# A change to a kernel

A Trainium2 kernel in Tile for eight cores. Each change is traced through the code before it is run; then its result is given, and at the end why.

## The inputs

From the reference program:

~~~python
D_MODEL = 1024
BATCH = 1
SEQ = 512
DEPTH = 2
POOL_WINDOWS = (2, 4, 8, 16)
N_POOL_GROUPS = len(POOL_WINDOWS)
POOL_WIDTH = D_MODEL
POOL_GROUP = POOL_WIDTH // N_POOL_GROUPS
SSD_EXPAND = 2
SSD_INNER = SSD_EXPAND * D_MODEL
SSD_HEAD_DIM = 64
SSD_HEADS = SSD_INNER // SSD_HEAD_DIM
SSD_GROUPS = 4
SSD_HEADS_PER_GROUP = SSD_HEADS // SSD_GROUPS
SSD_STATE = 128
SSD_CONV = 5
SSD_CHUNK = 128
SSD_CONV_CH = SSD_INNER + 2 * SSD_GROUPS * SSD_STATE
N_BRANCHES = 2
D_FF = 2816
FFN_CONV = 3
ALPHA = (2 * DEPTH) ** 0.25
BETA = (8 * DEPTH) ** -0.25
LN_EPS = 1e-5
RMS_EPS = 1e-5
IN_SPLITS = (POOL_WIDTH, POOL_WIDTH + SSD_INNER, POOL_WIDTH + SSD_INNER + SSD_CONV_CH,
             POOL_WIDTH + SSD_INNER + SSD_CONV_CH + 2 * SSD_HEADS)
IN_COLS = IN_SPLITS[-1] + N_BRANCHES * D_MODEL
kernel_name = 'hybrid_pool_ssd_convffn_encoder'
_drawn_inputs = setup_float32
def setup_float32(seed: int = 0) -> dict:
    key = jax.random.key(0)
    ks = jax.random.split(key, 21)
    nrm = lambda k, shp, sc: jax.random.normal(k, shp, jnp.float32) * sc
    L = DEPTH
    dt0 = jnp.exp(jax.random.uniform(ks[8], (L, 2, SSD_HEADS), jnp.float32,
                                     np.log(1e-3), np.log(1e-1)))
    return {
        'x': nrm(ks[0], (BATCH, SEQ, D_MODEL), 1.0),
        'w_in': nrm(ks[1], (L, D_MODEL, IN_COLS), D_MODEL ** -0.5),
        'pool_w': nrm(ks[2], (L, N_POOL_GROUPS, POOL_GROUP, POOL_GROUP), POOL_GROUP ** -0.5),
        'pool_scale': 1.0 + nrm(ks[3], (L, POOL_WIDTH), 0.02),
        'ssd_conv_w': nrm(ks[4], (L, SSD_CONV, SSD_CONV_CH), SSD_CONV ** -0.5),
        'ssd_conv_b': nrm(ks[5], (L, SSD_CONV_CH), 0.02),
        'a_log': jnp.log(jax.random.uniform(ks[6], (L, 2, SSD_HEADS), jnp.float32, 1.0, 16.0)),
        'dt_bias': dt0 + jnp.log(-jnp.expm1(-dt0)),
        'd_skip': 1.0 + nrm(ks[7], (L, SSD_HEADS), 0.02),
        'ssd_norm_g': 1.0 + nrm(ks[9], (L, SSD_INNER), 0.02),
        'w_ssd_proj': nrm(ks[10], (L, SSD_INNER, D_MODEL), SSD_INNER ** -0.5),
        'w_out': nrm(ks[11], (L, D_MODEL, D_MODEL), BETA * D_MODEL ** -0.5),
        'ln1_g': 1.0 + nrm(ks[12], (L, D_MODEL), 0.02),
        'ln1_b': nrm(ks[13], (L, D_MODEL), 0.02),
        'w_up': nrm(ks[14], (L, D_MODEL, 2 * D_FF), D_MODEL ** -0.5),
        'ffn_conv_w': nrm(ks[15], (L, FFN_CONV, 2 * D_FF), FFN_CONV ** -0.5),
        'ffn_conv_b': nrm(ks[16], (L, 2 * D_FF), 0.02),
        'w_down': nrm(ks[17], (L, D_FF, D_MODEL), BETA * D_FF ** -0.5),
        'ln2_g': 1.0 + nrm(ks[18], (L, D_MODEL), 0.02),
        'ln2_b': nrm(ks[19], (L, D_MODEL), 0.02),
    }
def setup_float32(seed=0):
    import zlib
    import numpy as np
    out = dict(_drawn_inputs(seed))
    spreads = {}
    factors = {'pool_scale': 8.0,
     'ssd_conv_b': 6.519,
     'd_skip': 8.0,
     'ssd_norm_g': 8.0,
     'ffn_conv_b': 6.077}
    for name, (base, spread) in spreads.items():
        noise = np.random.default_rng([zlib.crc32(name.encode()), seed]).standard_normal(out[name].shape)
        drawn = base * np.exp(spread * noise) if base else spread * noise
        out[name] = __import__('jax').numpy.asarray(drawn.astype(out[name].dtype))
    for name, factor in factors.items():
        out[name] = (out[name] * factor).astype(out[name].dtype)
    return out
def setup_inputs():
    return {k: jnp.asarray(v).astype(jnp.bfloat16) for k, v in setup_float32(0).items()}
~~~

## The kernel

This version passes the check below. Parts that the changes do not touch are left out, as marked.

~~~python
import numpy as np
import ml_dtypes
import concourse.bass as bass
from contextlib import ExitStack
from concourse import mybir
BF = mybir.dt.bfloat16
F32 = mybir.dt.float32
AF = mybir.ActivationFunctionType
OP = mybir.AluOpType
GROUPS = [list(range(8))]
L = 2
D = 1024
ALPHA = (2 * L) ** 0.25
EPS = 1e-5
FT = [(0, 128), (128, 128), (256, 96)]
MID = 240
HALF = ((0, 240), (240, 512))
SHARD = (30, 34)
AXES = ("core_a", "core_b", "hbm")
def input_shard_spec():
    return {
        "pool_w": (None, ("core_a", "core_b"), None, "hbm"),
        "pool_scale": (None, AXES),
        "a_log": (None, None, AXES),
        "dt_bias": (None, None, AXES),
        "d_skip": (None, AXES),
        "w_down": (None, AXES, None),
    }
# ... lines 29 to 44 left out
def _consts():
    k = np.arange(128)
    ident = np.eye(128)
    tf = (k[:, None] <= k[None, :]).astype(np.float32)
    tb = (k[:, None] >= k[None, :]).astype(np.float32)
    sf = (k[:, None] > k[None, :]).astype(np.float32)
    sb = (k[:, None] < k[None, :]).astype(np.float32)
    o1 = np.ones((128, 128))
    return np.concatenate([ident, tf, tb, sf, sb, o1, o1 / 1024.0, o1 / 512.0], axis=1).astype(ml_dtypes.bfloat16)
A_CW, A_CWB = 0, 10
A_CB, A_CBB = 15, 17
A_PS = 18
NA = 19
B_NG = 0
# ... lines 59 to 61 left out
NB = 72
def kernel(tc, ins, outs):
# ... lines 64 to 67 left out
    V, S, G, T, SP = nc.vector, nc.scalar, nc.gpsimd, nc.tensor, nc.sync
    with ExitStack() as es:
        cp = es.enter_context(tc.sbuf_pool(name="const", bufs=1))
        wp = es.enter_context(tc.sbuf_pool(name="wts", bufs=1))
        ap = es.enter_context(tc.sbuf_pool(name="acts", bufs=1))
        tp = es.enter_context(tc.sbuf_pool(name="tmp", bufs=2))
        pmm = es.enter_context(tc.psum_pool(name="pmm", bufs=2))
        pw = es.enter_context(tc.psum_pool(name="pw", bufs=2))
        py = es.enter_context(tc.psum_pool(name="py", bufs=1))
        psm = es.enter_context(tc.psum_pool(name="psm", bufs=1))
        pf = es.enter_context(tc.psum_pool(name="pf", bufs=1))
        def mmp(shape, dt=F32, name="mmp"):
            return pmm.tile(shape, dt, name=name, tag="mm")
        def wps(shape, dt=F32, name="wps"):
            return pw.tile(shape, dt, name=name, tag="w")
        def sps(shape, dt=F32, name="sps"):
            return psm.tile(shape, dt, name=name, tag="s")
        def fps_(shape, dt=F32, name="fil"):
            return pf.tile(shape, dt, name=name, tag="f")
        def yps(t, shape, name):
            return py.tile(shape, F32, name=name, tag=f"y{t}")
        x_tok = ap.tile([128, 4, D], BF, name="x_tok", tag="bl")
        cst = cp.tile([128, 8, 128], BF, name="cst")
        S.dma_start(out=cst[:, 0, :], in_=ctab[:, 0:128])
        for i in range(4):
            (S if i == 1 else SP).dma_start(out=x_tok[:, i, :], in_=ins["x"][0, 128 * i : 128 * i + 128, :])
        pid = nc.partition_id()
        grp = pid // 2
        ident, tf, tb, sf, sb, ones1, onesD, onesG = [cst[:, i, :] for i in range(8)]
        tri = (tf, tb)
        strict = (sf, sb)
        eps = cp.tile([128, 1], F32, name="eps")
        junk = cp.tile([128, 1], F32, name="junk")
        V.memset(eps[:], EPS)
        dtb = cp.tile([128, L, 8], BF, name="dtb")
        alg = cp.tile([128, L, 8], BF, name="alg")
        S.dma_start(out=dtb[:], in_=ins["dt_bias"][:, :, :].rearrange("l d h -> (l d h)").partition_broadcast(128))
        S.dma_start(out=alg[:], in_=ins["a_log"][:, :, :].rearrange("l d h -> (l d h)").partition_broadcast(128))
        S.activation(junk[:], eps[:], AF.Exp)
        wsrc = cp.tile([128, 256], BF, name="wsrc")
        V.memset(wsrc[:], 0.0)
        wt = fps_([128, 256], name="warm")
        for _ in range(13):
            T.matmul(wt[:], wsrc[:, 0:128], wsrc[:], start=True, stop=True)
        rowsA = cp.tile([NA, L, 128], BF, name="rowsA")
        rowsB = cp.tile([NB, L, 128], BF, name="rowsB")
        V.memset(rowsB[:], 0.0)
        dsr = cp.tile([128, L * 4], BF, name="dsr")
        dcol = cp.tile([128, L, 2], F32, name="dcol")
        cw, cb_ = ins["ssd_conv_w"], ins["ssd_conv_b"]
        c0 = pid * 256
        cB = 2048 + pid * 128
        def load_early_rows():
            G.dma_start(out=rowsA[A_CWB : A_CWB + 5, :, :], in_=cw[:, :, bass.ds(cB, 128)].rearrange("l k c -> k l c"))
            G.dma_start(out=rowsA[A_CBB : A_CBB + 1, :, :], in_=cb_[:, bass.ds(cB, 128)].unsqueeze(0))
            for t in range(2):
                G.dma_start(
                    out=rowsA[A_CW + 5 * t : A_CW + 5 * t + 5, :, :],
                    in_=cw[:, :, bass.ds(c0 + 128 * t, 128)].rearrange("l k c -> k l c"),
                )
            G.dma_start(
                out=rowsA[A_CB : A_CB + 2, :, :], in_=cb_[:, bass.ds(c0, 256)].rearrange("l (k c) -> k l c", c=128)
            )
        def finish_rows():
            dv = dsr[:].rearrange("p (l h) -> p l h", l=L)
            V.tensor_copy(dcol[0:64, :, :], dv[0:64, :, 0:4:2])
            V.tensor_copy(dcol[64:128, :, :], dv[64:128, :, 1:4:2])
        def load_small():
            SP.dma_start(out=rowsA[A_PS : A_PS + 1, :, :], in_=ins["pool_scale"][:, :].unsqueeze(0))
            SP.dma_start(out=cst[:, 1:8, :], in_=ctab[:, 128:1024].rearrange("p (n c) -> p n c", n=7))
            SP.dma_start(out=dsr[:], in_=ins["d_skip"][:, :].rearrange("l h -> (l h)").partition_broadcast(128))
        ptb = cp.tile([128, 4, 144], BF, name="ptb")
        def load_late_rows():
            for gv in range(2):
                fo_ = pid * 352 + 2816 * gv
                fw, fb = ins["ffn_conv_w"], ins["ffn_conv_b"]
                for j in range(2):
# ... lines 145 to 154 left out
        def fw_row(gv, j):
            return B_FW + 6 * gv + 3 * j if j < 2 else B_FW2 + 3 * gv
        def fb_row(gv, j):
            return B_FB + 2 * gv + j if j < 2 else B_FB2 + gv
        colsA = cp.tile([128, L, NA], F32, name="colsA")
        colsB = cp.tile([128, L, NB], F32, name="colsB")
        nega = cp.tile([128, L, 8], F32, name="nega")
        w_in = ins["w_in"]
        def alloc_in(l):
            return dict(
                dt=wp.tile([128, 8, 64], BF, name=f"wdt{l}", tag="wdt"),
                B=wp.tile([128, 8, 128], BF, name=f"wB{l}", tag="wB"),
                xs=wp.tile([128, 8, 256], BF, name=f"wxs{l}", tag="wxs"),
                z=wp.tile([128, 8, 256], BF, name=f"wz{l}", tag="wz"),
                p=wp.tile([128, 8, 128], BF, name=f"wpl{l}", tag="wpl"),
                g0=wp.tile([128, 8, 128], BF, name=f"wg0{l}", tag="wg0"),
                g1=wp.tile([128, 8, 128], BF, name=f"wg1{l}", tag="wg1"),
                pm=wp.tile([128, 2, 128], BF, name=f"wpm{l}", tag="wpm"),
            )
        def load_norm_rows():
            SP.dma_start(out=rowsB[B_NG : B_NG + 16, :, :], in_=ins["ssd_norm_g"][:, :].rearrange("l (k c) -> k l c", c=128))
            for r, n in ((B_L1G, "ln1_g"), (B_L1B, "ln1_b"), (B_L2G, "ln2_g"), (B_L2B, "ln2_b")):
                SP.dma_start(out=rowsB[r : r + 8, :, :], in_=ins[n][:, :].rearrange("l (k c) -> k l c", c=128))
        def load_in(l, w):
            def ld(k, off, n):
                return SP.dma_start(out=w[k][:], in_=w_in[l, :, bass.ds(off, n)].rearrange("(k p) c -> p k c", p=128))
            r = [
                SP.dma_start(out=w["dt"][:], in_=w_in[l, :, 6144:6208].rearrange("(k p) c -> p k c", p=128)),
                ld("B", 3072 + cB, 128),
            ]
            if l == 0:
                load_small()
            r += [ld("xs", 3072 + c0, 256), ld("z", 1024 + c0, 256)]
            if l == 0:
                load_norm_rows()
            return r + [
                ld("p", pid * 128, 128),
                ld("g1", 7232 + pid * 128, 128),
                ld("g0", 6208 + pid * 128, 128),
                SP.dma_start(out=w["pm"][:], in_=ins["pool_w"][l, 0, :, :].rearrange("(k p) c -> p k c", p=128)),
            ]
        def load_ssd(l):
            ws = wp.tile([128, 16, D], BF, name=f"wssd{l}", tag="wssd")
            r = []
            for q in range(8):
                r.append(
                    SP.dma_start(
                        out=ws[:, 4 * (q % 4) : 4 * (q % 4) + 4, 512 * (q // 4) : 512 * (q // 4) + 512],
                        in_=ins["w_ssd_proj"][
                            l, 512 * (q % 4) : 512 * (q % 4) + 512, 512 * (q // 4) : 512 * (q // 4) + 512
                        ].rearrange("(k p) c -> p k c", p=128),
                    )
                )
            return ws, r
        def load_out(l):
            wo = wp.tile([128, 8, D], BF, name=f"wout{l}", tag="wout")
            r = []
            for q in range(4):
                r.append(
                    SP.dma_start(
                        out=wo[:, 2 * q : 2 * q + 2, :],
                        in_=ins["w_out"][l, 256 * q : 256 * q + 256, :].rearrange("(k p) c -> p k c", p=128),
                    )
                )
            return wo, r
        def load_ffn(l):
            wu = wp.tile([128, 2, 8, 352], BF, name=f"wup{l}", tag="wup")
            wd = wp.tile([128, 3, D], BF, name=f"wdn{l}", tag="wdn")
            r = []
            for gv in range(2):
                r.append(
                    SP.dma_start(
                        out=wu[:, gv, :, :],
                        in_=ins["w_up"][l, :, bass.ds(pid * 352 + 2816 * gv, 352)].rearrange("(k p) c -> p k c", p=128),
                    )
                )
# ... lines 231 to 233 left out
        def gate(loads, inst):
            for ld in loads:
                tc.add_manual_dep(
                    ld.ins,
                    inst.ins.name,
                    mybir.DependencyInfo(mybir.DependencyClass.Sync, mybir.DependencyReason.DATA),
                    reason="meter",
                )
        win = alloc_in(0)
        load_early_rows()
        load_late_rows()
        l_in = load_in(0, win)
        l_pt = SP.dma_start(out=ptb[:], in_=ptab[bass.ds(pid, 1), :, :].rearrange("o p (n c) -> (o p) n c", n=4))
        wssd, ls = load_ssd(0)
        wout, lo_ = load_out(0)
        pend, pend2, pend3, pend4 = ls[1:5], ls[5:7], ls[7:8] + lo_[0:3], lo_[3:4]
        def new_xT(nm):
            return ap.tile([128, 8, 512], BF, name=nm, tag="xT")
        xT = new_xT("xTi")
        for i in range(4):
            for q in range(2):
                ps = (wps if q else mmp)([128, 4, 128], BF, name="xtp")
                for d in range(4):
                    T.transpose(ps[:, d, :], x_tok[:, i, 512 * q + 128 * d : 512 * q + 128 * d + 128], ident)
                if q == 0:
                    V.tensor_copy(xT[:, 4 * q : 4 * q + 4, 128 * i : 128 * i + 128], ps[:])
                else:
                    last_xcp = S.copy(xT[:, 4 * q : 4 * q + 4, 128 * i : 128 * i + 128], ps[:])
        def order(inst, a):
            tc.add_manual_dep(
                inst.ins, a.ins.name,
                mybir.DependencyInfo(mybir.DependencyClass.NoSync, mybir.DependencyReason.DATA), reason="act table order",
            )
        def slice_x(nm, parts):
            n = sum(p[1] for p in parts)
            t = ap.tile([128, 8, n], BF, name=nm, tag=f"xo{n}")
            o = 0
            for base, w in parts:
                i = V.tensor_copy(t[:, :, o : o + w], xT[:, :, bass.ds(base + pid * w, w)])
                o += w
            return t, i
# ... lines 275 to 280 left out
        for l in range(L):
            ps = wps([128, NA], BF, name="rowsT")
            rowsT.append(T.transpose(ps[:], rowsA[:, l, :], ident[0:NA, 0:NA]))
            V.tensor_scalar(colsA[:, l, 0:A_PS], ps[:, 0:A_PS], 0.5, None, OP.mult)
            V.tensor_copy(colsA[:, l, A_PS:NA], ps[:, A_PS:NA])
        def late_cols(after_pe, after_v):
            for l in range(L):
                ps = (fps_ if l else sps)([128, NB], BF, name="rowsT2")
                order(T.transpose(ps[:], rowsB[:, l, :], ident[0:NB, 0:NB]), after_pe)
                order(V.tensor_copy(colsB[:, l, :], ps[:]), after_v)
        def expand_ln(l, after):
            lnx = ap.tile([128, 4, 8, 64], BF, name=f"lnx{l}", tag="lnx")
            for n, r in enumerate((B_L1G, B_L1B, B_L2G, B_L2B)):
                order(G.tensor_copy(lnx[:, n, :, :], colsB[:, l, r : r + 8].unsqueeze(2).to_broadcast([128, 8, 64])), after)
            return lnx
        def expand_ng(l, after):
            ngx = ap.tile([128, 2, 8, 64], BF, name=f"ngx{l}", tag="ngx")
            for t in range(2):
                order(
                    G.tensor_copy(
                        ngx[:, t, :, :], colsB[:, l, B_NG + t : B_NG + 16 : 2].unsqueeze(2).to_broadcast([128, 8, 64])
                    ),
                    after,
                )
            return ngx
        def cA(l, r):
            return colsA[:, l, r : r + 1]
        def cB_(l, r, w=128):
            return colsB[0:w, l, r : r + 1]
        def rhs_x(d):
            return xT[:, d, :]
        def in_half(ps, w, k0, h):
            lo, hi = HALF[h]
            first = None
            for d in range(8):
                last = T.matmul(
                    ps[:, lo:hi], w[:, d, k0 : k0 + 128], xT[:, d, lo:hi], start=(h == 0 and d == 0), stop=(d == 7),
                    skip_group_check=True,
                )
                first = first or last
            return first, last
        def in_tile(w, k0, nm, alloc=mmp):
            ps = alloc([128, 512], name=nm)
            first, _ = in_half(ps, w, k0, 0)
            in_half(ps, w, k0, 1)
            return ps, first
        def table(func, *after):
            inst = S.activation(junk[:], eps[:], func)
            for a in after:
                order(inst, a)
            return inst
        def build_diags(l, eng, after, after_all):
            dgc = ap.tile([128, 10, 128], BF, name=f"dgc{l}", tag="dgc")
            for n, w in enumerate((A_CWB, A_CW + 5)):
                for k in range(5):
                    col = w + k
                    e = eng or V
                    i = e.tensor_scalar(dgc[:, 5 * n + k, :], ident, colsA[:, l, col : col + 1], None, OP.mult)
                    if after is not None and (n or after_all):
                        order(i, after)
            return dgc
        th_x = [None]
        def silu_from_half(xh, dst, eng=None):
            th = tp.tile([128, 512], F32, name="th", tag="cacc", bufs=4)
            th_x[0] = S.activation(th[:], xh, AF.Tanh)
            return (eng or V).scalar_tensor_tensor(dst, th[:], 1.0, xh, OP.add, OP.mult)
        last_cv = [None]
        cum_l = [None]
        cur = [0]
        def conv_pe(ps, n, pc, dst, br, mid=None):
            cin = tp.tile([128, 512], BF, name="cin", tag="cin", bufs=3)
            ci = S.copy(cin[:], ps[:])
            for k in (2, 0, 1, 3, 4):
                sft = k - 2
                a, b = ((-sft, 512), (0, 512 + sft)) if sft < 0 else ((0, 512 - sft), (sft, 512))
                last_cv[0] = T.matmul(
                    pc[:, a[0] : a[1]], dgc[:, 5 * n + k, :], cin[:, b[0] : b[1]], start=(k == 2), stop=(k == 4),
                    skip_group_check=True,
                )
            th = tp.tile([128, 512], F32, name="th", tag="cacc", bufs=4)
            th_x[0] = S.activation(th[:], pc[:], AF.Tanh, bias=cA(cur[0], br))
            if mid is not None:
                mid()
            pb = tp.tile([128, 512], F32, name="pb", tag="cacc", bufs=4)
            pb_i = S.activation(pb[:], pc[:], AF.Identity, bias=cA(cur[0], br))
            order(pb_i, th_x[0])
            si = V.scalar_tensor_tensor(dst, th[:], 1.0, pb[:], OP.add, OP.mult)
            return ci, si
        acc_i = [None]
        def conv_head(l, ps, wr, br):
            acc = tp.tile([128, 512], F32, name="cacc", tag="cacc", bufs=4)
            acc_i[0] = S.activation(acc[:], ps[:], AF.Identity, bias=cA(l, br), scale=cA(l, wr + 2))
            return acc
        def conv_taps(l, ps, acc, wr):
            for k in (0, 1, 3, 4):
                sft = k - 2
                a, b = ((-sft, 512), (0, 512 + sft)) if sft < 0 else ((0, 512 - sft), (sft, 512))
                V.scalar_tensor_tensor(
                    acc[:, a[0] : a[1]], ps[:, b[0] : b[1]], cA(l, wr + k), acc[:, a[0] : a[1]], OP.mult, OP.add
                )
        def warm(t, n):
            wt = fps_([128, 256], name="warm")
            for _ in range(n):
                T.matmul(wt[:], ident, t[:].rearrange("p d c -> p (d c)"), start=True, stop=True)
        ln_i = [None]
        filled = [None]
        mu_l = [None]
        def fill(spec, key, after):
            if not isinstance(spec, dict) or not spec.get(key):
                return None
            wt = yps(1, [128, 256], "warm")
            for _ in range(spec[key]):
                after_, after = after, T.matmul(wt[:], ident, wsrc[:], start=True, stop=True)
                order(after, after_)
            filled[0] = after
            return after
        def layer_norm(*a):
            return run_out(ln_stages(*a))
        def run_out(gen):
            try:
                while True:
                    next(gen)
            except StopIteration as e:
                return e.value
# ... lines 405 to 407 left out
        def ln_stages(which, n, srcs, xo, lnx, splits, sfx, nwarm, last):
            gx, bx = lnx[:, 2 * which, :, 0:n], lnx[:, 2 * which + 1, :, 0:n]
            def tl(nm):
                return tp.tile([128, 8, n], BF, name=nm, tag=nm + sfx, bufs=1)
# ... lines 412 to 415 left out
            for (a, b), src in zip(ds, srcs):
                rb_i = V.scalar_tensor_tensor(rb[:, a:b, :], xo[:, a:b, :], ALPHA, src, OP.mult, OP.add)
                if sfx in ("m1", "m2"):
                    order(rb_i, last_rb[0])
# ... lines 420 to 447 left out
            sd = tp.tile([128, n], F32, name="sd", tag="sd" + sfx, bufs=1)
# ... lines 449 to 452 left out
            rs = tp.tile([128, n], F32, name="rs", tag="rs" + sfx, bufs=1)
            xn = ap.tile([128, 8, n], BF, name="xn", tag="xn" + sfx)
            for a, b in splits:
# ... lines 456 to 458 left out
                )
                ln_i[0] = V.tensor_tensor(xn[:, :, a:b], cg[:, :, a:b], bx[:, :, a:b], OP.add)
                if sfx == "a":
                    order(ln_i[0], last_rb[0])
            return xn
        def allgather(xT, pieces):
            with tc.collective(
                replica_groups=GROUPS, shared_outs=[xT[:, :, lo:hi] for lo, hi, _ in pieces], sems=len(pieces)
            ) as cc:
                for k, (lo, hi, src) in enumerate(pieces):
                    i = cc.remote_dma_broadcast_einops(
                        xT[:, :, lo:hi], src, remote_sem=cc.sems[k], repeat="R p d f -> S p d (R f)"
                    )
                    cc.wait_inc(cc.sems[k], i, acquire=[xT[:, :, lo:hi]])
                return cc.last_trigger
        last_send = [None]
        def pair_gather(src, nm):
            al = (ap if nm == "bcA" else wp).tile([128, 8, 512], BF, name=nm, tag="agb" if nm == "bcA" else "wup")
            with tc.collective(replica_groups=GROUPS, shared_outs=[al[:]], sems=1) as cc:
                i = cc.remote_dma_broadcast_einops(al[:], src[:], remote_sem=cc.sems[0], repeat="R p f -> S p R f")
                cc.wait_inc(cc.sems[0], i, acquire=[al[:]])
            last_send[0] = cc.last_trigger
            return al
        ex = ap.tile([128, 16, 4], F32, name="ex", tag="ex")
        V.memset(ex[:], 0.0)
        for l in range(L):
# ... lines 485 to 487 left out
            def dt_tile(i):
                for d in range(8):
                    m = T.matmul(
                        dps[:, i, :], xT[:, d, 128 * i : 128 * i + 128], win["dt"][:, d, :],
                        start=(d == 0 and i == 0), stop=(d == 7), skip_group_check=True,
                    )
                return m
            psB = fps_([128, 512], name="psB")
            psX = [mmp([128, 512], name=f"psX{t}") for t in range(2)]
            if l == 0:
                for i in range(4):
                    last_dps = dt_tile(i)
                first_mm, _ = in_half(psB, win["B"], 0, 0)
                _, b = in_half(psB, win["B"], 0, 1)
                order(first_mm, last_dps)
                for i in rowsT:
                    order(i, first_mm)
                for t in range(2):
                    for h in range(2):
                        f, b2 = in_half(psX[t], win["xs"], 128 * t, h)
                        order(f, b)
                        b = b2
                acc0 = conv_head(l, psX[0], A_CW, A_CB)
            else:
                dt_tile(0)
                _, b = in_half(psB, win["B"], 0, 0)
                for t in range(2):
                    _, a = in_half(psX[t], win["xs"], 128 * t, 0)
                for i in range(1, 4):
                    last_dps = dt_tile(i)
                for t in range(2):
                    f, b = in_half(psX[t], win["xs"], 128 * t, 1)
                    if t == 0:
                        order(f, last_dps)
                f, b2 = in_half(psB, win["B"], 0, 1)
                order(f, b)
                acc0 = conv_head(l, psX[0], A_CW, A_CB)
            du = tp.tile([128, 4, 2, 4], F32, name="du", tag="du")
            for dr in range(2):
                du_i = V.tensor_tensor(
                    du[:, :, dr, :],
                    dps[:, :, bass.ds(pid * 4 + 32 * dr, 4)],
                    dtb[:, l, 4 * dr : 4 * dr + 4].unsqueeze(1).to_broadcast([128, 4, 4]),
                    OP.add,
                )
            dtv = tp.tile([128, 4, 2, 4], F32, name="dtv", tag="dtv")
            sp = S.activation(dtv[:], du[:], AF.Softplus)
            exp_ld = table(AF.Exp, sp)
            adt = ap.tile([128, 4, 2, 4], BF, name="adt", tag="adt")
# ... lines 537 to 549 left out
            cumS = tp.tile([128, 4, 4, 4], F32, name="cumS", tag="cumS")
# ... lines 551 to 553 left out
            V.tensor_tensor(ex[:, 4:15:5, :], tob[:, 1:4, :], ab[:, 1:4, :], OP.subtract)
            V.tensor_tensor(ex[:, 2:8:5, :], ex[:, 1:7:5, :], tof[:, 1:3, :], OP.add)
            V.tensor_tensor(ex[:, 8:14:5, :], ex[:, 9:15:5, :], tob[:, 1:3, :], OP.add)
            V.tensor_tensor(ex[:, 3:4, :], ex[:, 2:3, :], tof[:, 2:3, :], OP.add)
            V.tensor_tensor(ex[:, 12:13, :], ex[:, 13:14, :], tob[:, 1:2, :], OP.add)
            fac = tp.tile([128, 16, 4], F32, name="fac", tag="fac")
            S.activation(fac[:], ex[:], AF.Exp)
# ... lines 561 to 570 left out
            own = ap.tile([128, 512], BF, name="own", tag="own")
            xsT = [ap.tile([128, 512], BF, name=f"xsT{n}", tag=f"xsT{n}") for n in range(2)]
            bl = ap.tile([128, 4, 2, 4, 128], BF, name="bl", tag="bl")
# ... lines 574 to 582 left out
            adx = ap.tile([128, 6, 4, 64], BF, name="adx", tag="adx")
# ... lines 584 to 589 left out
            def conv_b():
                return conv_pe(psB, 0, yps(0, [128, 512], "cpsB"), own[:], A_CBB)
            def conv_x(acc):
                conv_taps(l, psX[0], acc, A_CW)
                if l == 0:
                    return conv_x1(lambda: silu_from_half(acc[:], xsT[0][:]))
                r = conv_x1()
                silu_from_half(acc[:], xsT[0][:])
                return r
            def conv_x1(mid=None):
                return conv_pe(psX[1], 1, wps([128, 512], name="cpsX"), xsT[1][:], A_CB + 1, mid)
            if l == 0:
# ... lines 602 to 605 left out
                order(acc_i[0], exp_ld)
                gate(pend, own_i)
            else:
                c1, xs1_i = conv_x(acc0)
# ... lines 610 to 613 left out
                order(exp_ld, ci)
                gate(pend, last_dps)
                gate(pend1, own_i)
            al = pair_gather(own, "bcA")
            def bc(n, sl):
                return al[:, bass.ds(grp + 4 * n, 1), sl].rearrange("p o f -> p (o f)")
            zs = ap.tile([128, 2, 512], BF, name="zs", tag="zs")
            psZ = [mmp([128, 512], name=f"psZ{t}") for t in range(2)]
            def z_half(t, h, after):
                f, last = in_half(psZ[t], win["z"], 128 * t, h)
                if after is not None:
                    order(f, after)
                return last
            zsi = []
            zsi_t = [None]
            def z_fin(t):
                th = tp.tile([128, 512], F32, name="th", tag="cacc", bufs=4)
                zt = S.activation(th[:], psZ[t][:], AF.Tanh, scale=0.5)
                order(zt, th_x[0])
                zsi_t[0] = zt
                zsi.append(V.scalar_tensor_tensor(zs[:, t, :], th[:], 1.0, psZ[t][:], OP.add, OP.mult))
            mz = z_half(0, 1, z_half(0, 0, last_cv[0]))
            z_fin(0)
            if l == 0:
                mz = z_half(1, 0, mz)
            tokx = ap.tile([128, 4, 256], BF, name="tokx", tag="tokx")
            tokB = ap.tile([128, 4, 128], BF, name="tokB", tag="tokB")
            xv = [ap.tile([128, 4, 4, 64], BF, name=f"xv{c}", tag=f"xv{c}") for c in range(4)]
            xb = [ap.tile([128, 4, 64], BF, name=f"xb{c}", tag=f"xb{c}") for c in range(4)]
# ... lines 643 to 669 left out
            Wd = ap.tile([128, 4, 4, 128], BF, name="Wd", tag="Wd")
            def decay(c, after):
                wp_ = wps([128, 4, 128], name="wdec")
                for h in range(4):
                    for dr in range(2):
                        m = T.matmul(
                            wp_[:, h, :], bl[:, c, dr, h, :], tri[dr], start=(h == 0 and dr == 0),
                            stop=(h == 3 and dr == 1), skip_group_check=True,
                        )
                        if h == 0 and dr == 0:
                            order(m, after)
                S.activation(Wd[:, c, :, :], wp_[:], AF.Exp)
                return m
# ... lines 683 to 685 left out
            ef = ap.tile([128, 2, 2, 512], BF, name="ef", tag="ef")
            ef_m = [None, None]
            def ef_mm(dr, after):
                c_lo, c_hi = (1, 4) if dr == 0 else (0, 3)
                for t in range(2):
                    ep = (mmp if dr else fps_ if t else sps)([128, 512], name="efp")
                    for c in range(c_lo, c_hi):
# ... lines 693 to 696 left out
                        )
                        order(mm, after)
                    ef_m[0] = mm
                    ef_m[1] = S.activation(ef[:, dr, t, 128 * c_lo : 128 * c_hi], ep[:, 128 * c_lo : 128 * c_hi], AF.Exp)
# ... lines 701 to 712 left out
            psP = yps(1, [128, 512], "psP")
            f, _ = in_half(psP, win["p"], 0, 0)
            order(f, m)
            _, m = in_half(psP, win["p"], 0, 1)
            uo = ap.tile([128, 512], BF, name="uo", tag="own")
            uo_i = S.copy(uo[:], psP[:])
            ul = pair_gather(uo, "plA")
            gate(pend2, uo_i)
            H = [ap.tile([128, 2, 256], BF, name=f"H{j}", tag=f"H{j}") for j in range(4)]
            m_wd = m
# ... lines 723 to 736 left out
            sc = ap.tile([128, 2, 4, 128], BF, name="sc", tag="sc")
            for dr in range(2):
                V.tensor_tensor(sc[:, dr, :, :], scp[:], tri[dr].unsqueeze(1).to_broadcast([128, 4, 128]), OP.mult)
            MT = ap.tile([128, 2, 4, 4, 128], BF, name="MT", tag="bl")
# ... lines 741 to 751 left out
            dg = tp.tile([128, 2, 128], BF, name="dg", tag="dg")
# ... lines 753 to 758 left out
            yo = ap.tile([128, 2, 2, 512], BF, name="yo", tag="adx")
            vv = [ap.tile([128, 512], BF, name=f"vv{t}", tag=f"vv{t}") for t in range(2)]
            vT = [ap.tile([128, 8, 64], BF, name=f"vT{t}", tag=f"vT{t}") for t in range(2)]
# ... lines 762 to 783 left out
                            order(ym, last_yf)
            for t in range(2):
                for dr in range(2):
                    fs = slice(128, 512) if dr == 0 else slice(0, 384)
                    last_yi = T.matmul(yt[t][:, fs], ident, yo[:, dr, t, fs], start=False, stop=(dr == 1), skip_group_check=True)
                last_vv = V.scalar_tensor_tensor(vv[t][:], yt[t][:], 0.5, zs[:, t, :], OP.mult, OP.mult)
            with tc.collective(replica_groups=GROUPS, shared_outs=[t[:] for t in vT], sems=2) as cc:
                for t in range(2):
                    i = cc.remote_dma_broadcast_einops(
                        vT[t][:].rearrange("p r (h f) -> p r h f", h=2), vv[t][:], remote_sem=cc.sems[t],
                        rearrange="R p (h S f) -> S p R h f", sizes={"h": 2, "f": 32}
                    )
                    cc.wait_inc(cc.sems[t], i, acquire=[vT[t][:]])
                vT_send = cc.last_trigger
            gs = ap.tile([128, 2, 512], BF, name="gs", tag="gs")
            sq_t = table(AF.Sqrt, H_i, ef_m[1], zsi_t[0])
            psG = [mmp([128, 512], name=f"psG{n}") for n in range(2)]
            def gate_half(n, k, h, after):
                f, b = in_half(psG[n], win[k], 0, h)
                order(f, after)
                return b
            def gate_fin(n, after):
                g = gs[:, 0, :] if n == 0 else tp.tile([128, 512], BF, name="g0s", tag="g0s", bufs=1)[:]
                ti = S.activation(g, psG[n][:], AF.Sigmoid)
                order(ti, after)
                return g, ti
            m = gate_half(1, "g0", 0, last_yi)
            qps = fps_([128, 4, 128], name="qps")
            for i in range(4):
                for t in range(2):
                    mq = T.matmul(
                        qps[:, i, :], ul[:, bass.ds(grp * 2 + t, 1), 128 * i : 128 * i + 128].rearrange("p o f -> p (o f)"),
                        win["pm"][:, t, :], start=(t == 0), stop=(t == 1),
                    )
                    order(mq, m)
            q = tp.tile([128, 4, 128], BF, name="q", tag="q", bufs=1)
            q_i = S.copy(q[:], qps[:])
            gate(pend3, q_i)
            m = gate_half(1, "g0", 1, mq)
            vg = tp.tile([128, 2, 8, 64], BF, name="vg", tag="vg", bufs=1)
            sqv = []
            for t in range(2):
                s2 = ap.tile([128, 8, 64], BF, name="sqv", tag=f"vv{t}")
                sq_i = V.tensor_tensor(s2[:], vT[t][:], vT[t][:], OP.mult)
                sqv.append(s2)
            for t in range(2):
                vg_i = V.tensor_tensor(vg[:, t, :, :], vT[t][:], ngx[:, t, :, :], OP.mult)
                order(vg_i, sq_i)
            ssq = sps([128, 4, 64], name="ssq")
            for t in range(2):
                for j in range(2):
                    mm = T.matmul(
                        ssq[:], onesG, sqv[t][:, j:8:2, :], start=(t == 0 and j == 0), stop=(t == 1 and j == 1)
                    )
                    order(mm, m)
            sd4 = tp.tile([128, 4, 64], F32, name="sd4", tag="sd4", bufs=1)
            sd_i = S.activation(sd4[:], ssq[:], AF.Sqrt, bias=eps[:])
            order(sd_i, q_i)
            pps = fps_([128, 512], name="pps")
            for i in range(4):
                mp = T.matmul(
                    pps[:, 128 * i : 128 * i + 128], q[:, i, :], ptb[:, i, 8:136], start=(i == 0), stop=False,
                    skip_group_check=True,
                )
                order(mp, mm)
            for i in range(4):
                if i > 0:
                    mp = T.matmul(
                        pps[:, 128 * i - 8 : 128 * i], q[:, i, :], ptb[:, i, 0:8], start=False, stop=True, skip_group_check=True
                    )
                if i < 3:
                    mp = T.matmul(
                        pps[:, 128 * i + 128 : 128 * i + 136], q[:, i, :], ptb[:, i, 136:144], start=False, stop=True,
                        skip_group_check=True,
                    )
            m = gate_half(0, "g1", 0, mp)
            m = gate_half(0, "g1", 1, m)
            g0s, t1 = gate_fin(1, sd_i)
            pp = tp.tile([128, 512], BF, name="pp", tag="pp", bufs=1)
            pp_i = S.activation(pp[:], pps[:], AF.Copy, scale=cA(l, A_PS))
            order(pp_i, t1)
            _, t0 = gate_fin(0, pp_i)
            gs_i = t0
            vs = tp.tile([128, 2, 8, 64], BF, name="vs", tag="vs", bufs=1)
            rsn = tp.tile([128, 4, 64], F32, name="rsn", tag="rsn", bufs=1)
            last_vl = [vg_i]
            def chain(inst):
                order(inst, last_vl[0])
                last_vl[0] = inst
            for g in range(5):
                if g < 4:
                    chain(V.reciprocal(rsn[:, g, :], sd4[:, g, :]))
                if g > 0:
                    p = g - 1
                    chain(
                        V.tensor_tensor(
                            vs[:, :, 2 * p : 2 * p + 2, :], vg[:, :, 2 * p : 2 * p + 2, :],
                            rsn[:, p, :].unsqueeze(1).unsqueeze(1).to_broadcast([128, 2, 2, 64]), OP.mult,
                        )
                    )
            gs_fin = V.tensor_tensor(gs[:, 1, :], pp[:], g0s, OP.mult)
            chain(gs_fin)
            gate(pend4, gs_fin)
            gT = ap.tile([128, 8, 2, 64], BF, name="gT", tag="gT")
            with tc.collective(replica_groups=GROUPS, shared_outs=[gT[:]], sems=1) as cc:
                (r,) = cc.sems
                i = cc.remote_dma_broadcast_einops(gT[:].rearrange("p r k (h f) -> p r k h f", h=2), gs[:], remote_sem=r, rearrange="R p k (h S f) -> S p R k h f", sizes={"h": 2, "f": 32})
                cc.wait_inc(r, i, acquire=[gT[:]])
            table(AF.Sqrt, t0)
            mg = [tp.tile([128, 4, 64], BF, name=f"mg{q}", tag=f"mg{q}", bufs=1) for q in range(2)]
            mg_a = None
            for q2 in range(2):
                so = yps(q2, [128, 4, 64], f"so{q2}")
                for g in range(4):
                    for kk in range(4):
                        k = 4 * g + kk
                        for d in range(4):
                            mm = T.matmul(
                                so[:, d, :], wssd[:, k, 512 * q2 + 128 * d : 512 * q2 + 128 * d + 128],
                                vs[:, kk % 2, 2 * g + kk // 2, :],
                                start=(k == 0 and d == 0), stop=(k == 15), skip_group_check=True,
                            )
                            order(mm, m)
                m = mm
                mg_i = V.tensor_tensor(mg[q2][:], so[:], gT[:, 4 * q2 : 4 * q2 + 4, 0, :], OP.mult)
                if q2:
                    order(mg_i, mg_a)
                else:
                    mg_f = mg_i
                mg_a = V.tensor_tensor(mg[q2][:], mg[q2][:], gT[:, 4 * q2 : 4 * q2 + 4, 1, :], OP.add)
            mix = [mmp([128, 4, 64], name=f"mix{q}") for q in range(2)]
            for kh in range(2):
                for q in range(2):
                    for k in range(4 * kh, 4 * kh + 4):
                        for d in range(4):
                            mm = T.matmul(
                                mix[q][:, d, :], wout[:, k, 512 * q + 128 * d : 512 * q + 128 * d + 128], mg[kh][:, k % 4, :],
                                start=(k == 0 and d == 0), stop=(k == 7), skip_group_check=True,
                            )
                            order(mm, m)
                    m = mm
            wup, wdn, lf = load_ffn(l)
            gate(lf[0:2], mg_f)
            parts = ((0, 16), (16, 16), (32, 32))
            lg = [
# ... lines 929 to 936 left out
            xA = [ap.tile([128, 8, 128], BF, name=f"xA{g}", tag=("tokx", "sc")[g]) for g in range(2)]
            dst = [xA[0][:], xA[1][:], xT[:, :, 256:512]]
            hT = [ap.tile([128, 512], BF, name=f"hT{j}", tag=f"xv{j}") for j in range(3)]
# ... lines 940 to 964 left out
            def conv(j, h):
# ... lines 966 to 968 left out
                for gv in range(2):
                    ps = pu[j][gv]
                    acc = tp.tile([128, 272], F32, name="facc", tag="facc", bufs=6)
                    rr = fw_row(gv, j)
                    S.activation(
                        acc[:w, 0 : b - a], ps[:w, a:b], AF.Identity, bias=cB_(l, fb_row(gv, j), w), scale=cB_(l, rr + 1, w)
                    )
                    s0 = 1 if h == 0 else 0
                    V.scalar_tensor_tensor(
                        acc[:w, s0 : b - a], ps[:w, a + s0 - 1 : b - 1], cB_(l, rr, w), acc[:w, s0 : b - a], OP.mult, OP.add
                    )
                    e0 = 1 if h == 1 else 0
                    V.scalar_tensor_tensor(
                        acc[:w, 0 : b - a - e0], ps[:w, a + 1 : b + 1 - e0], cB_(l, rr + 2, w), acc[:w, 0 : b - a - e0],
                        OP.mult, OP.add,
                    )
                    accs.append(acc)
                ge = tp.tile([128, 272], F32, name="ge", tag="facc", bufs=6)
# ... lines 987 to 989 left out
            with tc.collective(replica_groups=GROUPS, shared_outs=dst, sems=3) as cc:
                xn = []
                def send_ln(k):
                    xn.append(run_out(lg[k]))
                    i = cc.remote_dma_broadcast_einops(
                        dst[k], xn[k][:], remote_sem=cc.sems[k], repeat="R p d f -> S p d (R f)",
                    )
                    cc.wait_inc(cc.sems[k], i, acquire=[dst[k]])
# ... lines 998 to 1007 left out
                ag_send = cc.last_trigger
            gate(lf[2:4], ln_i[0])
            for g in range(2):
                G.tensor_copy(
# ... lines 1012 to 1028 left out
            dn = [
                ap.tile([128, 8, 240], BF, name="dnA", tag="adx"),
                ap.tile([128, 8, 272], BF, name="dnB", tag="bl"),
            ]
            rc = [
                ap.tile([128, 8, 8, 30], BF, name="rcA", tag="Wd"),
                ap.tile([128, 8, 8, 34], BF, name="rcB", tag="agb"),
            ]
            def send_dn(cc, h, p):
                dst = rc[h][:, :, 4 * p : 4 * p + 4, :]
                i = cc.remote_dma_broadcast_einops(
                    dst, dn[h][:, 4 * p : 4 * p + 4, :], remote_sem=cc.sems[2 * h + p], rearrange="R p d (S f) -> S p R d f"
                )
                cc.wait_inc(cc.sems[2 * h + p], i, acquire=[dst])
# ... lines 1043 to 1075 left out
            with tc.collective(replica_groups=GROUPS, shared_outs=xch, sems=4) as cc:
# ... lines 1077 to 1080 left out
                if l + 1 < L:
                    nxt = alloc_in(l + 1)
                    gate(load_in(l + 1, nxt), g00)
                for q in range(2):
                    tl = {}
# ... lines 1086 to 1119 left out
            else:
                fa = [
                    wp.tile([SHARD[h], 8, 1024], BF, name=f"fa{h}", tag=("wout", "wssd")[h]) for h in range(2)
                ]
                pieces = [fa[0][:], fa[1][:, :, 0:512], fa[1][:, :, 512:1024]]
                def send_out(cc, h):
                    n = SHARD[h]
                    w = 8 // (h + 1)
                    for p in range(h + 1):
                        fo = ap.tile([n, w, 128], BF, name=f"fo{h}{p}", tag=("ef", "adx", "own")[h + p])
# ... lines 1130 to 1161 left out
                for h in range(2):
                    lo, hi = HALF[h]
                    w = 1024 // (h + 1)
                    for p in range(h + 1):
                        od = SP.dma_start(
                            out=out[0, lo:hi, w * p : w * p + w].rearrange("(r p) f -> p r f", p=SHARD[h]),
                            in_=fa[h][:, :, w * p : w * p + w],
                        )
                        if h == 0:
                            gate([od], fo_i)
            if l + 1 < L:
                for h in range(2):
                    lo, hi = HALF[h]
                    allgather(nxT, [(lo, hi, xn[h][:])])
            if l + 1 < L:
                xT = nxT
                win = nxt
                wssd, ls = load_ssd(l + 1)
                wout, lo_ = load_out(l + 1)
                gate(ls[0:1], dn_i)
                pend, pend1, pend2, pend3, pend4 = ls[1:6], ls[6:8], lo_[0:1], lo_[1:4], []
                dgc = nxt_dgc
~~~

## The check

Each version is built for the chip and then run in the instruction-level simulator with its race detector on. The run must end, and the outputs must be finite and agree with the reference within bounds. A version can fail by a data race, a semaphore race, a deadlock, NaN or inf, wrong values, a read of memory that it has not written, or a refusal by the build. The simulator fills memory that was never written with NaN and refuses most reads of bytes that still belong to an earlier tile. Tile gives a tile its slot at its first write; tiles of one tag take their slots in the order in which the code first writes them, while other ready work may be reordered; a deadlock over slots is found when the kernel is built.

## Change 1, to the kernel above

~~~diff
--- before.py
+++ after.py
@@ -167,8 +167,7 @@
                 xs=wp.tile([128, 8, 256], BF, name=f"wxs{l}", tag="wxs"),
                 z=wp.tile([128, 8, 256], BF, name=f"wz{l}", tag="wz"),
                 p=wp.tile([128, 8, 128], BF, name=f"wpl{l}", tag="wpl"),
-                g0=wp.tile([128, 8, 128], BF, name=f"wg0{l}", tag="wg0"),
-                g1=wp.tile([128, 8, 128], BF, name=f"wg1{l}", tag="wg1"),
+                g=wp.tile([128, 8, 256], BF, name=f"wg{l}", tag="wg"),
                 pm=wp.tile([128, 2, 128], BF, name=f"wpm{l}", tag="wpm"),
             )
         def load_norm_rows():
@@ -189,8 +188,7 @@
                 load_norm_rows()
             return r + [
                 ld("p", pid * 128, 128),
-                ld("g1", 7232 + pid * 128, 128),
-                ld("g0", 6208 + pid * 128, 128),
+                ld("g", 6208 + pid * 256, 256),
                 SP.dma_start(out=w["pm"][:], in_=ins["pool_w"][l, 0, :, :].rearrange("(k p) c -> p k c", p=128)),
             ]
         def load_ssd(l):
@@ -246,7 +244,7 @@
         l_pt = SP.dma_start(out=ptb[:], in_=ptab[bass.ds(pid, 1), :, :].rearrange("o p (n c) -> (o p) n c", n=4))
         wssd, ls = load_ssd(0)
         wout, lo_ = load_out(0)
-        pend, pend2, pend3, pend4 = ls[1:5], ls[5:7], ls[7:8] + lo_[0:3], lo_[3:4]
+        pend, pend2, pend3, pend4 = ls[2:6], ls[6:7], ls[7:8] + lo_[0:3], lo_[3:4]
         def new_xT(nm):
             return ap.tile([128, 8, 512], BF, name=nm, tag="xT")
         xT = new_xT("xTi")
@@ -348,7 +346,7 @@
         cum_l = [None]
         cur = [0]
         def conv_pe(ps, n, pc, dst, br, mid=None):
-            cin = tp.tile([128, 512], BF, name="cin", tag="cin", bufs=3)
+            cin = tp.tile([128, 512], BF, name="cin", tag="cin", bufs=2)
             ci = S.copy(cin[:], ps[:])
             for k in (2, 0, 1, 3, 4):
                 sft = k - 2
@@ -795,19 +793,18 @@
                     )
                     cc.wait_inc(cc.sems[t], i, acquire=[vT[t][:]])
                 vT_send = cc.last_trigger
-            gs = ap.tile([128, 2, 512], BF, name="gs", tag="gs")
+            gs = ap.tile([128, 3, 512], BF, name="gs", tag="gs")
             sq_t = table(AF.Sqrt, H_i, ef_m[1], zsi_t[0])
             psG = [mmp([128, 512], name=f"psG{n}") for n in range(2)]
-            def gate_half(n, k, h, after):
-                f, b = in_half(psG[n], win[k], 0, h)
+            def gate_half(n, h, after):
+                f, b = in_half(psG[n], win["g"], 128 * n, h)
                 order(f, after)
                 return b
             def gate_fin(n, after):
-                g = gs[:, 0, :] if n == 0 else tp.tile([128, 512], BF, name="g0s", tag="g0s", bufs=1)[:]
-                ti = S.activation(g, psG[n][:], AF.Sigmoid)
+                ti = S.activation(gs[:, n, :], psG[n][:], AF.Sigmoid)
                 order(ti, after)
-                return g, ti
-            m = gate_half(1, "g0", 0, last_yi)
+                return ti
+            m = gate_half(1, 0, last_yi)
             qps = fps_([128, 4, 128], name="qps")
             for i in range(4):
                 for t in range(2):
@@ -818,8 +815,8 @@
                     order(mq, m)
             q = tp.tile([128, 4, 128], BF, name="q", tag="q", bufs=1)
             q_i = S.copy(q[:], qps[:])
-            gate(pend3, q_i)
-            m = gate_half(1, "g0", 1, mq)
+            gate(pend3, mq)
+            m = gate_half(1, 1, mq)
             vg = tp.tile([128, 2, 8, 64], BF, name="vg", tag="vg", bufs=1)
             sqv = []
             for t in range(2):
@@ -856,14 +853,12 @@
                         pps[:, 128 * i + 128 : 128 * i + 136], q[:, i, :], ptb[:, i, 136:144], start=False, stop=True,
                         skip_group_check=True,
                     )
-            m = gate_half(0, "g1", 0, mp)
-            m = gate_half(0, "g1", 1, m)
-            g0s, t1 = gate_fin(1, sd_i)
-            pp = tp.tile([128, 512], BF, name="pp", tag="pp", bufs=1)
-            pp_i = S.activation(pp[:], pps[:], AF.Copy, scale=cA(l, A_PS))
+            m = gate_half(0, 0, mp)
+            m = gate_half(0, 1, m)
+            t1 = gate_fin(1, sd_i)
+            pp_i = S.activation(gs[:, 2, :], pps[:], AF.Copy, scale=cA(l, A_PS))
             order(pp_i, t1)
-            _, t0 = gate_fin(0, pp_i)
-            gs_i = t0
+            t0 = gate_fin(0, pp_i)
             vs = tp.tile([128, 2, 8, 64], BF, name="vs", tag="vs", bufs=1)
             rsn = tp.tile([128, 4, 64], F32, name="rsn", tag="rsn", bufs=1)
             last_vl = [vg_i]
@@ -881,15 +876,19 @@
                             rsn[:, p, :].unsqueeze(1).unsqueeze(1).to_broadcast([128, 2, 2, 64]), OP.mult,
                         )
                     )
-            gs_fin = V.tensor_tensor(gs[:, 1, :], pp[:], g0s, OP.mult)
-            chain(gs_fin)
-            gate(pend4, gs_fin)
-            gT = ap.tile([128, 8, 2, 64], BF, name="gT", tag="gT")
+            gate(pend4, last_vl[0])
+            gT = ap.tile([128, 8, 3, 64], BF, name="gT", tag="gT")
             with tc.collective(replica_groups=GROUPS, shared_outs=[gT[:]], sems=1) as cc:
                 (r,) = cc.sems
                 i = cc.remote_dma_broadcast_einops(gT[:].rearrange("p r k (h f) -> p r k h f", h=2), gs[:], remote_sem=r, rearrange="R p k (h S f) -> S p R k h f", sizes={"h": 2, "f": 32})
                 cc.wait_inc(r, i, acquire=[gT[:]])
             table(AF.Sqrt, t0)
+            pg = tp.tile([128, 4, 2, 64], BF, name="pg", tag="q", bufs=1)
+            pg_i = V.tensor_tensor(
+                pg[:], gT[:, 0:4, 0:2, :], gT[:, :, 2, :].rearrange("p (a b) f -> p a b f", b=2), OP.mult
+            )
+            order(pg_i, last_vl[0])
+            pgv = pg[:].rearrange("p a b f -> p (a b) f")
             mg = [tp.tile([128, 4, 64], BF, name=f"mg{q}", tag=f"mg{q}", bufs=1) for q in range(2)]
             mg_a = None
             for q2 in range(2):
@@ -905,12 +904,15 @@
                             )
                             order(mm, m)
                 m = mm
-                mg_i = V.tensor_tensor(mg[q2][:], so[:], gT[:, 4 * q2 : 4 * q2 + 4, 0, :], OP.mult)
+                mg_i = V.tensor_tensor(
+                    mg[q2][:].rearrange("p (a b) f -> p a b f", b=2), so[:].rearrange("p (a b) f -> p a b f", b=2),
+                    gT[:, 4 + 2 * q2 : 6 + 2 * q2, 0:2, :], OP.mult,
+                )
                 if q2:
                     order(mg_i, mg_a)
                 else:
                     mg_f = mg_i
-                mg_a = V.tensor_tensor(mg[q2][:], mg[q2][:], gT[:, 4 * q2 : 4 * q2 + 4, 1, :], OP.add)
+                mg_a = V.tensor_tensor(mg[q2][:], mg[q2][:], pgv[:, 4 * q2 : 4 * q2 + 4, :], OP.add)
             mix = [mmp([128, 4, 64], name=f"mix{q}") for q in range(2)]
             for kh in range(2):
                 for q in range(2):
@@ -1179,5 +1181,5 @@
                 wssd, ls = load_ssd(l + 1)
                 wout, lo_ = load_out(l + 1)
                 gate(ls[0:1], dn_i)
-                pend, pend1, pend2, pend3, pend4 = ls[1:6], ls[6:8], lo_[0:1], lo_[1:4], []
+                pend, pend1, pend2, pend3, pend4 = ls[1:6], ls[6:8], lo_[0:1], lo_[1:3], lo_[3:4]
                 dgc = nxt_dgc
~~~

### Trace

1. The diff, in order.
 - `alloc_in`: tags `wg0` and `wg1` (two [128,8,128]) become `wg` ([128,8,256]).
 - `load_in`: two loads become `ld("g", 6208 + pid * 256, 256)`; the returned list drops from 8 to 7 entries.
 - Layer 0 `pend` lists regroup the gated weight loads.
 - `cin`: bufs 3 to 2.
 - `gs`: [128,2,512] to [128,3,512]; `gate_half` and `gate_fin` lose a key and the tile `g0s`; `pp` goes into `gs[:, 2, :]`.
 - `gate(pend3, q_i)` becomes `gate(pend3, mq)`; `gate(pend4, gs_fin)` becomes `gate(pend4, last_vl[0])`.
 - The product `pp*g0s` leaves; `gT` becomes [128,8,3,64]; new tile `pg` in tag `q`.
 - `mg_i` and `mg_a` read new slices.
 - Layer 1 `pend3` and `pend4` split `lo_[1:4]`.

2. Column range of the new load. Is the last core in bounds? IN_COLS is 1024+2048+3072+64+2048 = 8256. For pid 7 the load starts at 6208+1792 = 8000 and ends at 8256, exact. For pid 0 it covers 6208 to 6463; for pid 3 it covers 6976 to 7231; pid 4 starts at 7232. So cores 0 to 3 hold all of the old `g0` range and cores 4 to 7 all of the old `g1` range, each as two 128-column blocks.

3. Which weights does each matmul use? `in_half(psG[n], win["g"], 128 * n, h)` slices `w[:, d, k0 : k0 + 128]`: n=0 takes columns 0:128 and n=1 takes 128:256 of a 256-wide tile. Both fit, and `gate_fin(n)` writes `gs[:, n, :]`. Core r therefore puts block 2r+k (of 16) in slot k. PSUM allocation is as before: `psG` has two tiles of tag `mm`, first half with `start` at h=0, d=0, second half continuing without it. In one bank the clear reaches all 2 KiB, so columns 240 to 511 have clear bits and the second half's first matmul overwrites there, as the Trainium skill's PSUM page states. Nothing else opens a group in either bank between the halves.

4. The gather. Do the shapes match? Source `gs` is p, k=3, 512 = h 2 × S 8 × f 32. Destination `gT` [128,8,3,64] is viewed as p r k h f with h=2, f=32. The pattern `R p k (h S f) -> S p R k h f` gives p, R=8, 3, 2, 32, equal element for element. Only k changed, and no factor in the pattern names it. One semaphore and `acquire=[gT[:]]` still cover the whole destination.

5. Does the consumer pick the right blocks? `gT[:, 0:4, 0:2, :]` at (a,b) is pool gate block 2a+b. `gT[:, :, 2, :]` viewed with `b=2` is pooled block 2a+b, from core 2a+b, whose `win["p"]` range is `pid * 128`; its `pool_scale` row is sharded likewise. First trip (0,0): gate block 0 with pooled core 0. Middle (1,1): source core 1, slot 1, block 3, with core 3. Last (3,1): block 7 with core 7. `pgv` flattens contiguously to blocks 0 to 7. For `mg_i`, q2=0 reads cores 4 and 5, blocks 0 to 3 of the SSD gate; q2=1 reads cores 6 and 7, blocks 4 to 7. These match `so` columns 512*q2+128*d. `mg_a` adds `pgv[:, 4*q2 : 4*q2+4]`. The old code had slot 0 = `g1` sigmoid multiplying `so` and slot 1 = pool × `g0`, so the algebra is the same.

6. Legality on VectorE. `pg_i` has two SBUF inputs and an SBUF output, all bf16 at partition 0, so no different-quadrant pair arises. The shapes are [128,4,2,64] for all three. `mg_i` has one PSUM input (`so`) and one SBUF input, which keeps to the limit of one PSUM tensor input that the PSUM page gives. Each operand has at most three free dims; the scalar-operands page describes this form as three 3-D patterns. Steps 192, 64, 1 for `gT` and 128, 64, 1 for `so` stay inside a row.

7. Tag `q`, one slot: could `pg` clobber `q` or lock? `q` is 512 bf16 = 1024 bytes and `pg` is 4*2*64 = 512 bf16, equal. First writes run `q`(0), `pg`(0), `q`(1), `pg`(1), in code order. `q` frees after the `pps` matmuls, which `pp_i`, and hence the send of `gs`, already needs. `pg` frees after the second `mg_a`, long before layer 1's `S.copy(q...)`. No cycle.

8. Cross-core wait: does anything ahead of the send on a queue need `gT`? `gs` is now written by ScalarE alone: `t1`, `pp_i`, `t0`. None needs a VectorE step after `pg_i`. On VectorE, `order(pg_i, last_vl[0])` puts `pg_i` behind the last `vs` multiply, whose inputs are `sd4` and `vg`, themselves independent of `gT`. The removed product took away one VectorE input to the send; the three ScalarE writers are tracked as accessors of `gs`, so the send waits for all of them.

9. `cin` with two slots. Each layer calls `conv_pe` twice, for `psB` and `psX[1]`. Third allocation (layer 1) reuses the slot of layer 0's first, whose reader is five `T.matmul` that need only `cin` and `dgc`. Neither waits on layer 1. Closed.

10. Gates. Layer 0: ls[0:2] free, ls[2:6], ls[6], ls[7]+lo_[0:3], lo_[3]: every load appears once. Layer 1: ls[0], ls[1:6], ls[6:8], lo_[0], lo_[1:3], lo_[3]: also complete. Could `lo_[3]` held on `last_vl[0]` block SP ahead of something `last_vl[0]` needs? The following printed SP loads are `load_ffn`, needed only after `mix`; the `vs` chain needs `vT`, `sd4` and `ngx`. `wssd` and `wout` are first used by `so` and `mix`, after that chain. `mq` is the last `qps` matmul, earlier than `q_i`, so that gate only opens sooner.

11. Space. `wg` is 4096 bytes against 2×2048. `gs` and `gT` add 1024 each; `g0s`, `pp` and one `cin` slot give back 3×1024. The total shrinks.

12. Removed names: `gs_i`, `gs_fin`, `g0s`, `pp`. No printed line still reads them. `l_in` is shorter by one, and no printed line uses it, so nothing is held against it.

13. Layer 1 reload of `wg`: the load goes through tag `wg` and `gate(load_in(l + 1, nxt), g00)`; the layer 0 readers are the four `gate_half` halves, already issued before `so`. Tile's release orders the write behind them.

14. Weighing: no fault was found. The riskiest new access is `pg_i` reading three slots of `gT` from different cores; `cc.wait_inc(r, i, acquire=[gT[:]])` orders it and the block count of step 5 makes it right. The forecast is a pass, with possible uses of `l_in` and the removed names in left-out lines as the remaining doubt.

Verdict before the run: it passes the check (chance of passing: 87 in 100).

### Result

The version passed the check.

## Why change 1 passed

A near version was refused by the build:

~~~text
ValueError: Not enough space for pool "tmp" with 37.9375 kb per partition, max_allocated=0 in MemoryType.SB. There was 36.9375 kb per partition left
Pool allocated at kernel.py:84
~~~

From that version to this one:

~~~diff
--- before.py
+++ after.py
@@ -347,5 +347,5 @@
         cur = [0]
         def conv_pe(ps, n, pc, dst, br, mid=None):
-            cin = tp.tile([128, 512], BF, name="cin", tag="cin", bufs=3)
+            cin = tp.tile([128, 512], BF, name="cin", tag="cin", bufs=2)
             ci = S.copy(cin[:], ps[:])
             for k in (2, 0, 1, 3, 4):
@@ -884,5 +884,5 @@
                 cc.wait_inc(r, i, acquire=[gT[:]])
             table(AF.Sqrt, t0)
-            pg = tp.tile([128, 4, 2, 64], BF, name="pg", tag="pg", bufs=1)
+            pg = tp.tile([128, 4, 2, 64], BF, name="pg", tag="q", bufs=1)
             pg_i = V.tensor_tensor(
                 pg[:], gT[:, 0:4, 0:2, :], gT[:, :, 2, :].rearrange("p (a b) f -> p a b f", b=2), OP.mult
~~~

Space is the tightest place. The near version's message prints `tmp` at 37.9375 kb with 36.9375 kb left, short by exactly 1 kb. From there, two lines differ: `cin` goes from `bufs=3` to `bufs=2`, and `pg` moves from its own tag to `tag="q"`. Each saves 1 kb: a `cin` slot is 512 bf16 and `pg` is 4*2*64 bf16, both 1024 bytes per partition. So `tmp` needs 35.9375 kb here, with 1 kb spare. Either edit alone would reach 36.9375 kb, which by the sum just fits (not run). The rule, from the message, is that a pool must fit what the others leave.

Sharing is safe. `q` has `bufs=1`; its readers are the `pps` matmuls, which `pp_i` needs before `gs` can be sent, and `pg_i` reads the gathered `gT`. With two `cin` slots, the slot of a third write is free once the first tile's five matmuls are done.

Values hold too: `ld("g", 6208 + pid * 256, 256)` gives core r blocks 2r and 2r+1, so `gT[:, 0:4, 0:2, :]` is the pool gate and `gT[:, 4 + 2 * q2 : 6 + 2 * q2, 0:2, :]` the SSD gate. `acquire=[gT[:]]` holds `pg_i` and `mg_i` for the count.

On a chip. No chip run of this version is shown, and a pass in the simulator leaves that open.

The trace in hindsight. The forecast was right. Step 5 decided the values, and steps 7, 9 and 11 the space and the slot sharing. Step 11's sum recounts: 2048 bytes added, 3072 returned, net 1024 less, with `wg` equal to the two tiles it replaces.

Step 8 is false at "whose inputs are `sd4` and `vg`": the multiply reads `vg` and `rsn`, and `rsn` is the reciprocal of `sd4`. Step 9 is false at "need only `cin` and `dgc`": the five matmuls also need the PSUM tile `pc`. Neither alters the finding.

Step 9's two calls per layer rest partly on left-out lines. The pass settles the doubts of steps 12 and 14, possible uses of `l_in` and of removed names in left-out lines, for this build and run.

To carry over. When a change to a nearly full kernel adds a tile, sum the per-partition bytes of each pool it touches. When the new tile shares a one-slot tag, check that the earlier tile's last reader already precedes the new tile's input.
